# A change to a kernel

A Trainium2 kernel in raw Bass. Each change is traced through the code before it is run; then its result is given, and at the end why.

## The inputs

From the reference program:

~~~python
D_MODEL = 1024
BATCH = 1
SEQ = 128
DEPTH = 1
DEC_BATCH = 1
DEC_SEQ = 256
PAST_LEN = 128
GRID_W = 64
HY_WIDTH = D_MODEL // 4
RG_WIDTH = D_MODEL // 4
HG_WIDTH = D_MODEL // 4
RET_WIDTH = D_MODEL - HY_WIDTH - RG_WIDTH - HG_WIDTH
HY_ORDER = 2
HY_SHORT = 3
HY_EMB = 33
HY_BANDS = (HY_EMB - 1) // 2
HY_FFN = 64
HY_DECAY_TARGET = 1e-2
HY_DECAY_SHORT = 0.3
HY_DECAY_LONG = 1.5
RG_HEADS = 8
RG_HEAD_DIM = RG_WIDTH // RG_HEADS
RG_CONV = 4
RG_C = 8.0
HG_HEADS = 4
HG_DK = HG_WIDTH // HG_HEADS
HG_DV = HG_WIDTH // HG_HEADS
HG_CHUNK = 32
RET_HEADS = 4
RET_DH = RET_WIDTH // RET_HEADS
RET_CHUNK = 64
ROPE_BASE = 10000.0
N_EXPERTS = 16
N_GROUPS = 4
E_PER_GROUP = N_EXPERTS // N_GROUPS
TOP_K = 2
D_EXPERT = 512
N_MOD = 6
EPS = 1e-6
PROJ_SPLITS = ((HY_ORDER + 1) * HY_WIDTH, RG_WIDTH, RG_WIDTH,
               HG_WIDTH, HG_WIDTH, HG_WIDTH, HG_WIDTH, HG_WIDTH,
               RET_WIDTH, RET_WIDTH, RET_WIDTH, RET_WIDTH)
PROJ_WIDTH = sum(PROJ_SPLITS)
~~~

The reference program's inputs, by name, type and shape:

~~~text
x_prompt: float32 [1, 128, 1024]
x_sample: float32 [1, 256, 1024]
state_rglru: float32 [1, 1, 2, 256]
state_hgrn: float32 [1, 1, 2, 4, 64, 64]
state_ret: float32 [1, 1, 2, 4, 64, 64]
c: float32 [1, 1024]
c_ctx: float32 [1024]
norm1: float32 [1, 1024]
norm2: float32 [1, 1024]
norm_final: float32 [1024]
w_ada: float32 [1, 1024, 6144]
b_ada: float32 [1, 6144]
w_in: float32 [1, 1024, 3584]
w_out: float32 [1, 1024, 1024]
hy_conv_w: float32 [1, 3, 768]
hy_conv_b: float32 [1, 768]
hy_w1: float32 [1, 33, 64]
hy_b1: float32 [1, 64]
hy_w2: float32 [1, 64, 64]
hy_b2: float32 [1, 64]
hy_w3: float32 [1, 64, 1024]
hy_d: float32 [1, 2, 256]
rg_conv_w: float32 [1, 4, 256]
rg_conv_b: float32 [1, 256]
rg_wa: float32 [1, 2, 8, 32, 32]
rg_ba: float32 [1, 2, 256]
rg_wx: float32 [1, 2, 8, 32, 32]
rg_bx: float32 [1, 2, 256]
rg_lambda: float32 [1, 2, 256]
hg_lb: float32 [1, 2, 256]
hg_norm: float32 [1, 256]
ret_decay: float32 [1, 2, 4]
w_router: float32 [1024, 16]
router_bias: float32 [16]
w_gate: float32 [1, 16, 1024, 512]
w_up: float32 [1, 16, 1024, 512]
w_down: float32 [1, 16, 512, 1024]
~~~

## The kernel

This version passes the check below. Parts that the changes do not touch are left out, as marked.

~~~python
import math
from contextlib import ExitStack
import numpy as np
import concourse.bass as bass
from concourse import mybir
ALU = mybir.AluOpType
ACT = mybir.ActivationFunctionType
AX = mybir.AxisListType
F32 = mybir.dt.float32
I32 = mybir.dt.int32
U8 = mybir.dt.uint8
F16 = mybir.dt.float16
P = 128
D = 1024
KT = D // P
CTX, LAT = 128, 256
TOK = CTX + LAT
NT = TOK // P
# ... lines 19 to 22 left out
ROWS = 96
# ... lines 24 to 28 left out
HYC = 256
# ... lines 30 to 35 left out
NLEV = len(LEVELS) + 1
# ... lines 37 to 43 left out
def shape_constants():
# ... lines 45 to 55 left out
    put("sel12", np.repeat(np.eye(ADA_CHUNKS), 2, axis=1))
# ... lines 57 to 103 left out
    put("selc", np.repeat(pick, P, axis=1))
# ... lines 105 to 109 left out
    deltas = np.abs(np.linspace(np.log(1e-2) / 1.5, np.log(1e-2) / 0.3, HYC))
# ... lines 111 to 117 left out
    win = np.concatenate(wins, 0).reshape(NT, P, HYC).transpose(1, 0, 2).reshape(P, NT * HYC)
# ... lines 119 to 125 left out
def backbone_step(nc, cols, A, O):
# ... lines 127 to 129 left out
    NS = 3
# ... lines 131 to 134 left out
    with ctx:
# ... lines 136 to 163 left out
        hgn = sb("hgn", [P, HYC])
# ... lines 165 to 183 left out
        RGG = mb("RGG", [P, 2, TOK])
        HQ = mb("HQ", [P, 2 * TOK])
        HX = mb("HX", [P, 2, 2 * TOK])
        HK = mb("HK", [P, 2, 2 * TOK])
        HTOT = mb("HTOT", [P, 2, 6])
        TMH = mb("TMH", [P, NT, 2 * HYC])
        HF = mb("HF", [P, 3, 2, 2, HYC])
        HNY = mb("HNY", [1, 2, 2, HYC])
# ... lines 192 to 212 left out
        W = t_at(1536, 1536).rearrange("p (d n) -> p d n", d=2)
# ... lines 214 to 226 left out
        ZT = t_at(3584, 768).rearrange("p (t n) -> p t n", t=2)
# ... lines 228 to 234 left out
        hf = HF[:, :, :, :, :].rearrange("p u r o c -> p (u r o c)")
        mask_in = hf[:, 0:NLEV * 2 * P]
# ... lines 237 to 254 left out
        G2 = eb("G2", [P, 2, D])
        gw = eb("gw", [P, NT, 2])
        lst = eb("lst", [P, NT * E], I32)
        rows = eb("rows", [P, NT, 2], I32)
# ... lines 259 to 262 left out
        GR = eb("GR", [P, 3, NT * NG])
        PS = eb("PS", [P, NT * NG, 6])
        SEL = eb("SEL", [P, E, P], F16)
        h2tok = [xe[0], xe[1], ye[0]]
        YG = [slot[3 + k][:, :, :].rearrange("p k n -> p (k n)")[:, 0:NT * D].rearrange("p (j n) -> p j n", j=NT)
              for k in range(2)]
        SO = xeTa[:, 0].rearrange("p k n -> p (k n)")[:, 0:2 * NT * P].rearrange("p (i n) -> p i n", i=2 * NT)
        yp = [y[:, 0:2 * PACK].rearrange("p (h c) -> p h c", h=2) for y in ye]
        NF = he[:, :, :].rearrange("p a n -> p (a n)")
        moe.close()
        XR = x_in
        psum = ctx.enter_context(nc.psum_tensor("psum", [P, 8, 512], F32))
        filled = [sem(f"filled{b}") for b in range(8)]
        emptied = [sem(f"emptied{b}") for b in range(8)]
        loaded = [sem(f"loaded{i}") for i in range(2 * NS)]
# ... lines 278 to 284 stand in the diff
            "ho_var", "hq_exp", "ht_filled", "ht_ready", "hy_done", "late_in", "lev_arg", "lev_exp",
            "lev_ready", "kl_zero", "logits_exp", "mod1", "n2_ready", "n2_rstd", "n2_sq", "n2_var", "nf_in", "pads",
            "pool_step", "qd", "res_in", "rg_a", "rg_b", "rg_b2", "rg_r", "rgo", "ro_gexp", "ro_ready",
            "ro_rstd", "ro_var", "rope", "route", "rs_ready", "rtail", "sc_zero", "sel", "sel_used", "siluc",
            "siluc_exp", "sp_abs", "sp_in", "sp_ready", "state_out", "states0", "u_ready", "up_done",
            "vec_in", "x1", "x2", "x_in", "x_rstd", "x_sq", "x_var", "xc_ready", "xe0", "xe1", "xn_ready",
            "xt_filled", "xt_ready", "y_out0", "y_out1", "ya", "yb", "z1")}
        block = ctx.enter_context(nc.Block())
        uses = {}
        def claim(eng, key):
            n = len(uses)
            uses[key] = n
            if n >= 8:
                eng.wait_ge(emptied[n % 8], n // 8)
            return psum[:, n % 8, :]
# ... lines 300 to 307 left out
        def taken(eng, key):
            n = uses[key]
            eng.wait_ge(emptied[n % 8], n // 8 + 1)
# ... lines 311 to 345 left out
        def _(pe):
            mm = nc.tensor.matmul
            tr = nc.tensor.transpose
            pe.wait_ge(s["first_in"], 16)
# ... lines 350 to 363 left out
            def ada_post(n):
                ada_seen.append(n)
                taken(pe, ("ada", n))
                if n // 2 in (2, 5):
                    for c in range(2):
                        o = claim(pe, ("adag", n, c))
                        mm(o[:, :], C("selc")[:, tile(c)], modrow[:, n % 2, :], start=True, stop=False)
                        fill(mm(o[:, :], C("sel12")[0:ADA_CHUNKS, 2 * n:2 * n + 1].to_broadcast([ADA_CHUNKS, P]),
                                bada[:, :], start=False, stop=True), ("adag", n, c))
                else:
                    o = claim(pe, ("adac", n))
                    for q in range(4):
                        mm(o[:, 2 * q:2 * q + 2], modrow[:, n % 2, tile(q)], C("pick"), start=True, stop=False)
                        last = mm(o[:, 2 * q:2 * q + 2], bada[:, tile(q)], C("sel12")[0:ADA_CHUNKS, 2 * n:2 * n + 2],
                                  start=False, stop=True)
                    fill(last, ("adac", n))
            ada(0)
            pe.wait_ge(s["filt_in"], 16 * N_FILT)
# ... lines 382 to 384 left out
            ada_post(0)
# ... lines 386 to 389 left out
            ada_post(1)
# ... lines 391 to 397 left out
            ada_post(2)
            pe.wait_ge(s["const_in"], 16)
            pe.wait_ge(s["fsq_ready"], 1)
            for g, js in enumerate(((0,), (1, 2))):
                o = claim(pe, ("fss", g))
                for q in range(2):
                    for j in js:
                        for d in range(2):
                            last = mm(o[:, q * HYC:q * HYC + HYC], C("ones"), FSQ[q][:, j, d * HYC:d * HYC + HYC],
                                      start=(j == js[0] and d == 0), stop=(j == js[-1] and d == 1))
                fill(last, ("fss", g))
            ada_post(3)
# ... lines 410 to 427 left out
            for g, js in enumerate(((0,), (1, 2))):
                o = claim(pe, ("fn", g))
                for j in js:
                    last = mm(o[0:1, :], C("alt"), FS[:, j, :], start=(j == js[0]), stop=(j == js[-1]))
                fill(last, ("fn", g))
# ... lines 433 to 446 left out
            for kt in range(KT):
                taken(pe, ("xT", kt))
# ... lines 449 to 453 left out
            for lev in range(NLEV):
# ... lines 455 to 474 left out
                if 1 <= lev <= 6:
                    ada_post(3 + lev)
# ... lines 477 to 487 left out
            for d in range(2):
                taken(pe, ("kt", d))
# ... lines 490 to 496 left out
            for par in range(2):
                for d in range(2):
                    taken(pe, ("lev", NLEV - 1, d, par))
                taken(pe, ("lev2", NLEV - 1, par))
            for j in range(NT):
                o = claim(pe, ("ho", j))
                first = True
                if j == 1:
                    for d in range(2):
                        taken(pe, ("hU", d))
# ... lines 507 to 531 left out
            pe.wait_ge(s["bd_ready"], 16 * 16)
# ... lines 533 to 539 left out
            def spectra(n):
                for u in range(3):
                    o = claim(pe, ("V", n, u))
                    for r in range(2):
                        last = dft(o[:, r * HYC:r * HYC + HYC], u, r, lambda j: VT[:, j, :])
                    fill(last, ("V", n, u))
                for u in range(3):
                    taken(pe, ("V", n, u))
# ... lines 548 to 567 left out
            for j in range(NT):
                taken(pe, ("vt", 0, j))
# ... lines 570 to 572 left out
            for j in range(NT):
                taken(pe, ("vt", 1, j))
            spectra(1)
            for i in range(4):
                taken(pe, ("in", 5, i))
# ... lines 578 to 600 left out
            taken(pe, "rkt")
# ... lines 602 to 606 left out
            for par in range(2):
                taken(pe, ("rsc", par))
            for j in range(NT):
                o = claim(pe, ("ro", j))
                first = True
                if j == 1:
                    for h in range(4):
                        taken(pe, ("rsl", h))
# ... lines 615 to 636 left out
            for t in range(2):
                taken(pe, ("hm", t))
            w = [chunk(pe, ("out", n)) for n in range(2)]
            banks = {}
            for j in range(NT):
                for n in range(2):
                    banks[j, n] = claim(pe, ("out", n, j))
                    for kt in range(KT - 2):
                        mm(banks[j, n][:, :], hT[:, kt, tile(j)], w[n][:, kt, :], start=(kt == 0), stop=False)
            turn("rm", RO, "ro_ready", 1)
            for t in range(2):
                taken(pe, ("rm", t))
            for j in range(NT):
                for n in range(2):
                    for kt in (KT - 2, KT - 1):
                        last = mm(banks[j, n][:, :], hT[:, kt, tile(j)], w[n][:, kt, :], start=False, stop=(kt == KT - 1))
# ... lines 653 to 661 stand in the diff
                    last = tr(o[:, tile(j)], h2tok[j][:, tile(kt)], ident)
                fill(last, ("x2T", kt))
            for kt in range(KT):
                taken(pe, ("x2T", kt))
            o = claim(pe, "logits")
            for j in range(NT):
                for kt in range(KT):
                    last = mm(o[:, j * E:j * E + E], hT[:, kt, tile(j)], wr[:, kt, :], start=(kt == 0),
                              stop=(kt == KT - 1))
            fill(last, "logits")
            for j in range(NT):
                for half in range(2):
                    o = claim(pe, ("h2", j, half))
# ... lines 675 to 680 stand in the diff
                for i in range(j + 1):
                    mm(o[:, j * E:j * E + E], C("triu") if i == j else C("ones"), RT[:, 6, i, :],
                       start=(i == 0), stop=(i == j))
            for i in range(NT):
                last = mm(o[:, NT * E:NT * E + E], C("ones"), RT[:, 6, i, :], start=(i == 0), stop=(i == NT - 1))
            fill(last, "places")
            o = claim(pe, "lst")
            for j in range(NT):
                pe.wait_ge(s["sel"], j + 1)
                for e in range(E):
                    last = mm(o[:, e:e + 1], SEL[:, e, :], tokid16[:, j:j + 1], start=(j == 0 and e == 0),
                              stop=(j == NT - 1), skip_group_check=True)
                if j < NT - 1:
                    last.then_inc(s["sel_used"], 1)
# ... lines 695 to 726 left out
            def experts(it, first, last_pair):
                for p in range(2):
# ... lines 729 to 750 left out
                    down(1, w).then_inc(s["down_done"], 1)
# ... lines 752 to 780 left out
            def link(ins):
                count[0] += 1
                ins.then_inc(s[name], 1)
                eng.wait_ge(s[name], count[0])
            return link
        @block.sync
        def _(sp):
# ... lines 788 to 790 left out
            for i, (kind, n) in enumerate(PRE):
# ... lines 792 to 796 left out
                if i == 0:
                    for dst, src in vec_loads[:N_VEC // 2]:
                        sp.dma_start(dst, src, allow_slow_non_contiguous=True).then_inc(s["vec_in"], 16)
# ... lines 800 to 802 left out
                    sp.wait_ge(s["filt_in"], 16 * N_FILT)
                if i == 2:
                    sp.dma_start(const[:, FIRST:], A["const"][:, FIRST:]).then_inc(s["const_in"], 16)
                    sp.dma_start(mask_in, A["masks"]).then_inc(s["mask_in"], 16)
# ... lines 807 to 809 left out
                    sp.dma_start(hgn[:, :], A["hg_norm"].to_broadcast([P, HYC])).then_inc(s["late_in"], 16)
            def load_expert(e, p, k, it, signal=None):
                w = (A["w_gate"], A["w_up"], A["w_down"])[k]
                dst = slot[NS * p + k]
                src = w[0, e] if isinstance(e, int) else w[0, bass.ds(e, 1)].rearrange("o a b -> (o a) b")
                if k == 2:
                    dst = dst[:, :, :].rearrange("p k n -> p (k n)").rearrange("p (k d) -> p k d", d=D)
                    src = src.rearrange("(k p) d -> p k d", p=P)
                else:
                    dst = dst[:, :, :]
                    src = src.rearrange("(k p) f -> p k f", p=P)
                sp.dma_start(dst, src).then_inc(loaded[NS * p + k] if signal is None else signal, 16)
# ... lines 822 to 829 left out
            with sp.Fori(1, E // 2) as it:
                for p in range(2):
                    for k, what in enumerate(("gate_done", "up_done", "down_done")):
                        sp.wait_ge(s[what], 2 * it + p - 1)
                        load_expert(2 * it + p, p, k, it)
            with sp.If(further(sp) > 0):
                sp.wait_ge(s["down_done"], E)
                for k in range(3):
                    load_expert(sp.value_load(further_passes[0:1, 1:2], min_val=0, max_val=E - 1), 0, k, 0, s["o_w"])
                with sp.Fori(1, OVER) as o:
                    sp.wait_ge(s["o_down"], o)
                    e = sp.value_load(further_passes[0:1, bass.ds(o + 1, 1)], min_val=0, max_val=E - 1)
# ... lines 842 to 844 left out
        def _(pool):
# ... lines 846 to 849 left out
            def rstd(kind, dst, src):
                pool.wait_ge(s[kind + "_var"], 1)
                n = src.shape[-1]
                g.tensor_tensor(dst, src, mhalf[:, 0:n], ALU.pow).then_inc(s[kind + "_rstd"], 1)
# ... lines 854 to 861 left out
            pool.wait_ge(s["mask_in"], 16)
            g.tensor_copy(mask[:, :, :, :].rearrange("p l d q -> p (l d q)"), mask_in).then_inc(s["mask_ready"], 1)
# ... lines 864 to 877 left out
            for k, name in enumerate(("rg_wa", "rg_wx")):
                for q in range(4):
                    r = slice(q * 32, q * 32 + 32)
                    for d in range(2):
                        pool.dma_start(BD[r, d, k, :, q * 32:q * 32 + 32],
                                       A[name][0, d].rearrange("(t q) i j -> q i t j", q=4)[q]).then_inc(s["bd_ready"], 16)
            take(pool, ("rg", 1, 1, 1))
            pool.dma_start(XR[:, 0, :], A["x_prompt"][0]).then_inc(s["res_in"], 16)
            pool.dma_start(XR[:, 1:3, :], A["x_sample"][0].rearrange("(j p) d -> p j d", p=P)).then_inc(s["res_in"], 16)
# ... lines 887 to 896 left out
            for j in range(NT):
                for half in range(2):
                    taken(pool, ("h2", j, half))
            for j in range(NT):
                pool.dma_start(A["h2_rows"][tile(j), :], h2tok[j][:, :]).then_inc(s["h2_out"], 16)
            taken(pool, "lst")
            pool.wait_ge(s["h2_out"], 16 * NT)
            for n in range(E):
                if n >= 2:
                    pool.wait_ge(s["xt_filled"], n - 1)
                g.indirect_dma_start(out=xe[n % 2][0:ROWS, :], out_offset=None, in_=A["h2_rows"],
                                     in_offset=bass.IndirectOffsetOnAxis(ap=lst[0:ROWS, n:n + 1], axis=0)
                                     ).then_inc(s[f"xe{n % 2}"], 16)
            with pool.If(further(pool) > 0):
                for o in range(OVER):
                    pool.wait_ge(s["o_lst"], o + 1)
                    pool.wait_ge(s["xt_filled"], E) if o == 0 else pool.wait_ge(s["o_xt"], o)
                    g.indirect_dma_start(out=xe[0][0:ROWS, :], out_offset=None, in_=A["h2_rows"],
                                         in_offset=bass.IndirectOffsetOnAxis(ap=lsto[0:ROWS, o:o + 1], axis=0)
                                         ).then_inc(s["o_xe"], 16)
                pool.wait_ge(s["o_out"], 32 * OVER)
            for p in range(2):
                pool.wait_ge(s[f"y_out{p}"], 32 * E // 2)
# ... lines 920 to 926 stand in the diff
            link = steps(act, "act_step")
            a = nc.scalar.activation
            act.dma_start(const[:, 0:FIRST], A["const"][:, 0:FIRST]).then_inc(s["first_in"], 16)
            for dst, src in vec_loads[N_VEC // 2:]:
                act.dma_start(dst, src, allow_slow_non_contiguous=True).then_inc(s["vec_in"], 16)
            act.dma_start(w1[0:HY_EMB, :], A["hy_w1"][0]).then_inc(s["filt_in"], 16)
            act.dma_start(w2[0:HY_FFN, :], A["hy_w2"][0]).then_inc(s["filt_in"], 16)
            act.dma_start(w3[0:HY_FFN, :], A["hy_w3"][0]).then_inc(s["filt_in"], 16)
            act.dma_start(b12[0:HY_FFN, 0:1], A["hy_b1"].rearrange("b n -> n b"),
                          allow_slow_non_contiguous=True).then_inc(s["filt_in"], 16)
            act.dma_start(b12[0:HY_FFN, 1:2], A["hy_b2"].rearrange("b n -> n b"),
                          allow_slow_non_contiguous=True).then_inc(s["filt_in"], 16)
            act.dma_start(z_t[0:HY_EMB, :], A["z_table"]).then_inc(s["filt_in"], 16)
            act.dma_start(win, A["window"].rearrange("p (j n) -> p j n", j=NT)).then_inc(s["filt_in"], 16)
            taken(act, "vcols")
            a(sige[:, :], VC[:, 0:16], ACT.Exp, scale=-1.0).then_inc(s["siluc_exp"], 1)
            act.wait_ge(s["sp_in"], 1)
            link(a(sptmp[:, 0, :], SC16[:, :], ACT.Abs))
            a(sptmp[:, 1, :], sptmp[:, 0, :], ACT.Exp, scale=-1.0).then_inc(s["sp_abs"], 1)
# ... lines 946 to 949 left out
            def modrow_out(n):
                o = take(act, ("ada", n))
                if n >= 2:
                    take(act, ("adag", n - 2, 1) if (n - 2) // 2 in (2, 5) else ("adac", n - 2))
                give(a(modrow[:, n % 2, :], o[:, :], ACT.Copy), ("ada", n))
            def gate_out(n, dst):
                for c in range(2):
                    o = take(act, ("adag", n, c))
                    give(a(dst[:, c, (n % 2) * CW:(n % 2) * CW + CW], o[:, :], ACT.Copy), ("adag", n, c))
            modrow_out(0)
            act.wait_ge(s["fu_arg"], 1)
            a(fu[1][0:HY_FFN, :], fu[0][0:HY_FFN, :], ACT.Sin).then_inc(s["fu_sin"], 1)
            modrow_out(1)
            act.wait_ge(s["fu_arg"], 2)
            a(fu[1][0:HY_FFN, :], fu[0][0:HY_FFN, :], ACT.Sin).then_inc(s["fu_sin"], 1)
            modrow_out(2)
            modrow_out(3)
            for j in range(NT):
                for q in range(2):
                    taken(act, ("fh", j, q))
# ... lines 970 to 973 left out
            for g in range(2):
                taken(act, ("fss", g))
            a(FRS, FRS, ACT.Sqrt).then_inc(s["frs_sqrt"], 1)
            act.wait_ge(s["mod1"], 1)
            for kt in range(1, KT, 2):
                o = take(act, ("xT", kt))
                for c, r in ((0, slice(0, CTX)), (1, slice(CTX, TOK))):
                    last = a(hT[:, kt, r], o[:, r], ACT.Identity, scale=AB[:, 0, kt, c:c + 1], bias=MC[:, 0, kt, c:c + 1])
                give(last, ("xT", kt))
            for i in range(4):
                o = take(act, ("in", 2, i))
                dst = RGG[:, i, :] if i < 2 else HQ[:, (i - 2) * TOK:(i - 1) * TOK]
                give(a(dst, o[:, 0:TOK], ACT.Copy), ("in", 2, i))
            act.wait_ge(s["fs_ready"], 1)
            for i in range(4):
                o = take(act, ("in", 3, i))
                give(a(LF[:, i // 2, (i % 2) * TOK:(i % 2 + 1) * TOK], o[:, 0:TOK], ACT.Copy), ("in", 3, i))
            for i in range(4):
                taken(act, ("in", 3, i))
            link(a(W, LF, ACT.Abs))
            link(a(W, W, ACT.Exp, scale=-1.0))
            a(W, W, ACT.Ln, bias=1.0).then_inc(s["hg_abs"], 1)
            a(HK[:, :, :], LF, ACT.Exp).then_inc(s["hg_exp"], 1)
            for g in range(2):
                taken(act, ("fn", g))
            for i in (2, 3):
                taken(act, ("in", 2, i))
            a(QL[:, 0, :], HQ[:, :], ACT.Exp, scale=-1.0).then_inc(s["hq_exp"], 1)
            for j in range(NT):
                o = take(act, ("in", 4, j))
                give(a(TMH[:, j, :], o[:, :], ACT.Copy), ("in", 4, j))
            for n in (0, 1):
                for i in range(4):
                    o = take(act, ("in", n, i))
                    a(CU[:, 4 * n + i, SEG_C:SEG_C + CTX], o[:, 0:CTX], ACT.Copy)
                    give(a(CU[:, 4 * n + i, SEG_L:SEG_L + LAT], o[:, CTX:TOK], ACT.Copy), ("in", n, i))
            for lev in range(NLEV):
# ... lines 1011 to 1014 left out
                if 1 <= lev <= 6:
                    modrow_out(3 + lev)
                if lev in (2, 3):
                    gate_out(2 + lev, G1)
# ... lines 1019 to 1024 left out
            a(HGATE, TMH[:, :, HYC:2 * HYC], ACT.Exp, scale=-1.0).then_inc(s["ho_gexp"], 1)
            for j in range(NT):
                o = take(act, ("ho", j))
                give(a(HO[:, j, :], o[:, 0:HYC], ACT.Copy), ("ho", j))
            for i in range(4):
                o = take(act, ("in", 5, i))
                give(a(PR[:, i, :], o[:, 0:TOK], ACT.Copy, scale=1.0 if i < 2 else DH ** -0.5), ("in", 5, i))
            for j in range(NT):
                o = take(act, ("in", 6, j))
                give(a(TMR[:, j, :], o[:, :], ACT.Copy), ("in", 6, j))
            for t in range(2):
                o = take(act, ("hm", t))
                give(a(hT[:, 4 + t, :], o[:, 0:TOK], ACT.Copy), ("hm", t))
            act.wait_ge(s["gelu_arg"], 1)
            for d in range(2):
                for k in range(2):
                    for t in range(2):
                        o = take(act, ("rg", d, k, t))
                        c = 4 * k + 2 * d + t
                        give(a(RI[:, d, k, t, :], o[:, 0:RUN], ACT.Tanh, scale=0.5, bias=halfb[:, c:c + 1]),
                             ("rg", d, k, t))
            def vt_out(n):
                for j in range(NT):
                    o = take(act, ("vt", n, j))
                    give(a(VT[:, j, :], o[:, 0:HYC], ACT.Copy), ("vt", n, j))
            vt_out(0)
            for d in range(2):
                for t in range(2):
                    taken(act, ("rg", d, 0, t))
            for d in range(2):
                for t in range(2):
                    c = lamc[:, 2 * d + t:2 * d + t + 1]
                    a(RA[:, d, t, :], RI[:, d, 0, t, :], ACT.Exp, scale=c, bias=c)
                    last = a(RB[:, d, t, :], RI[:, d, 0, t, :], ACT.Tanh, scale=c, bias=c)
            last.then_inc(s["rg_a"], 1)
            a(HQ[:, :], HQ[:, :], ACT.Tanh, scale=math.sqrt(2.0 / math.pi)).then_inc(s["gelu_t"], 1)
            act.wait_ge(s["rg_b2"], 1)
            a(RB, RB, ACT.Sqrt, scale=-1.0).then_inc(s["rg_b"], 1)
# ... lines 1063 to 1065 left out
            for t in range(2):
                for d in range(2):
                    c = SC16[:, 12 + 2 * d + t:13 + 2 * d + t]
                    a(TAIL[:, d, t, :], cnt[:, 0:P] if d else cnt[:, P - 1::-1], ACT.Exp, scale=c)
                    last = a(EI[:, d, t, :], cnt[:, LAT:0:-1] if d else cnt[:, 1:LAT + 1], ACT.Exp, scale=c)
            last.then_inc(s["ei"], 1)
            for h in range(4):
                f, b = SC16[:, 4 + h:5 + h], SC16[:, 8 + h:9 + h]
                a(DEC[:, h, 0, :], C("dist_f"), ACT.Exp, scale=f)
                a(DTMP[:, h, :], C("dist_b"), ACT.Exp, scale=b)
                a(DEC[:, h, 1, :], C("dist_up"), ACT.Exp, scale=f)
                last = a(DEC[:, h, 2, :], C("dist_lo"), ACT.Exp, scale=b)
            last.then_inc(s["dec"], 1)
            act.wait_ge(s["rtail"], 1)
            a(RGATE, TMR[:, :, HYC:2 * HYC], ACT.Exp, scale=-1.0).then_inc(s["ro_gexp"], 1)
            o = take(act, "rkt")
            give(a(RKT.rearrange("p d t n -> p (d t n)"), o[:, :], ACT.Copy), "rkt")
            taken(act, "rU")
            act.wait_ge(s["rgo"], 1)
            for i, name in enumerate(("new_state_hgrn", "new_state_ret")):
                act.dma_start(O[name][0, 0].rearrange("d (t h) k v -> (h k) d t v", h=2), STO[:, 2 * i:2 * i + 2, :, :]
                              ).then_inc(s["state_out"], 16)
            act.dma_start(O["new_state_rglru"][0, 0].rearrange("d (t p) -> p d t", p=P),
                          RGO[:, :].rearrange("p (d t) -> p d t", d=2), allow_slow_non_contiguous=True).then_inc(s["state_out"], 16)
            for j in range(NT):
                o = take(act, ("ro", j))
                give(a(RO[:, j, :], o[:, 0:HYC], ACT.Copy), ("ro", j))
            for t in range(2):
# ... lines 1094 to 1107 stand in the diff
                    last = a(hT[:, kt, r], o[:, r], ACT.Identity, scale=AB[:, 1, kt, c:c + 1], bias=MC[:, 2, kt, c:c + 1])
                give(last, ("x2T", kt))
            for j in range(NT):
                for half in range(2):
                    o = take(act, ("h2", j, half))
                    give(a(h2tok[j][:, half * 512:half * 512 + 512], o[:, :], ACT.Copy), ("h2", j, half))
# ... lines 1114 to 1119 stand in the diff
                act.dma_start(rows.rearrange("r (h c) -> r h c", h=2)[:, :, 0:PACK], yp[p][0:ROWS, :, :]
                              ).then_inc(signal, 16)
                act.dma_start(rows.rearrange("(g r) (h c) -> r h g c", g=3, h=2)[:, :, :, PACK:CW],
                              yp[p][ROWS:P, :, :].rearrange("r h (g c) -> r h g c", g=3)).then_inc(signal, 16)
            def xt_out(n, p, it, lead):
                act.wait_ge(s["xt_filled"], n + 1)
                if not lead:
                    act.wait_ge(s["up_done"], n - 1)
                a(xeTa[:, p].rearrange("p (b k) n -> p b (k n)", b=2), psum[:, 0:2, 0:KT // 2 * ROWS], ACT.Copy
                  ).then_inc(s["xt_ready"], 1)
            def experts(it, first, last_pair):
                for p in range(2):
                    n = 2 * it + p
                    act.wait_ge(s["gate_done"], n + 1)
                    if not first:
                        act.wait_ge(s["ht_filled"], n - 1)
                    a(he[:, p, 0:PACK], psum[:, 2, 0:PACK], ACT.Exp, scale=-1.0).then_inc(s["g_exp"], 1)
                    if not (last_pair and p == 1):
                        xt_out(n + 1, 1 - p, it + p, first and p == 0)
                    act.wait_ge(s["down_done"], n + 1)
                    if not first:
                        act.wait_ge(s[f"y_out{p}"], 32 * it)
                    a(yp[p][:, 0, :], psum[:, 5, 0:PACK], ACT.Copy).then_inc(s["ya"], 1)
                    act.wait_ge(s["ya"], n + 1)
                    act.wait_ge(s["yb"], n + 1)
                    write_rows(n, p, s[f"y_out{p}"])
            xt_out(0, 0, 0, True)
            experts(0, True, False)
            with act.Fori(1, E // 2 - 1) as it:
                experts(it, False, False)
            experts(E // 2 - 1, False, True)
            with act.If(further(act) > 0):
                with act.Fori(0, OVER) as o:
                    act.wait_ge(s["o_xt"], o + 1)
                    a(xeTa[:, 0].rearrange("p (b k) n -> p b (k n)", b=2), psum[:, 0:2, 0:KT // 2 * ROWS], ACT.Copy
                      ).then_inc(s["o_xtr"], 1)
                    act.wait_ge(s["o_up"], o + 1)
                    a(he[:, 0, 0:PACK], psum[:, 2, 0:PACK], ACT.Exp, scale=-1.0).then_inc(s["o_exp"], 1)
# ... lines 1158 to 1173 stand in the diff
            v = nc.vector
            o = take(dve, "vcols")
            give(v.tensor_copy(VC[:, :], o[:, 0:NV]), "vcols")
            taken(dve, "vcols")
            dve.wait_ge(s["vec_in"], 16 * N_VEC)
            v.tensor_copy(SC16[:, 0:4], VC[:, VROWS["lam"]:VROWS["lam"] + 4]).then_inc(s["sp_in"], 1)
            v.tensor_scalar(halfb[:, :], VC[:, VROWS["rba"]:VROWS["rba"] + 8], 0.5, None, ALU.mult)
            dve.wait_ge(s["siluc_exp"], 1)
            link(v.memset(siluc[:, :, :], 0.0))
            link(v.tensor_scalar(sige[:, :], sige[:, :], 1.0, None, ALU.add))
            link(v.reciprocal(sige[:, :], sige[:, :]))
            v.tensor_tensor(siluc[:, :, 0:2].rearrange("p k c -> p c k"),
                            sige[:, :].rearrange("p (c k) -> p c k", c=2),
                            VC[:, 0:16].rearrange("p (c k) -> p c k", c=2), ALU.mult).then_inc(s["siluc"], 1)
# ... lines 1188 to 1206 left out
            def sine_arg(n):
# ... lines 1208 to 1210 left out
                taken(dve, ("fu", n))
# ... lines 1212 to 1221 left out
            dve.wait_ge(s["filt_in"], 16 * N_FILT)
# ... lines 1223 to 1226 left out
            for j in range(NT):
                for q in range(2):
                    o = take(dve, ("fh", j, q))
                    ins = v.tensor_tensor(FH[:, j, q, :, :], o[:, :].rearrange("p (d c) -> p d c", d=2),
                                          win[:, j, :].unsqueeze(1).to_broadcast([P, 2, HYC]), ALU.mult)
# ... lines 1232 to 1237 left out
            taken(dve, ("adac", 2))
            taken(dve, ("adac", 3))
# ... lines 1240 to 1255 left out
                            FH[:, :, :, 1, :].rearrange("p j o c -> p (j o) c"), ALU.add)
            v.tensor_tensor(FD.rearrange("p j (o c) -> p (j o) c", o=2),
                            FH[:, :, :, 0, :].rearrange("p j o c -> p (j o) c"),
                            FH[:, :, :, 1, :].rearrange("p j o c -> p (j o) c"), ALU.subtract).then_inc(s["fs_ready"], 1)
            modulate("xT", 0, range(0, KT, 2))
            dve.wait_ge(s["frs_sqrt"], 1)
            link(v.reciprocal(FRS, FRS))
            dve.wait_ge(s["mask_ready"], 1)
            for u in range(3):
                for r in range(2):
                    o = take(dve, ("fd", u, r))
                    give(v.tensor_tensor(HF[:, u, r].rearrange("p o c -> p (o c)"), o[:, :], FRS[:, min(u, 1), :],
                                         ALU.mult), ("fd", u, r))
            for g in range(2):
# ... lines 1270 to 1275 stand in the diff
            for d in range(2):
                dst = HX[:, 0, :] if d == 0 else W[:, 1, :]
                for t in range(2):
                    r = slice(t * TOK, t * TOK + TOK)
                    last = v.tensor_tensor_scan(dst[:, r], C("reset"), LF[:, d, r], 0.0, ALU.mult, ALU.add)
            link(last)
            wb = W[:, 1, :].rearrange("p (g n) -> p g n", n=P)
            xb = HX[:, 1, :].rearrange("p (g n) -> p g n", n=P)
            v.tensor_copy(HTOT[:, 0, :], HX[:, 0, :].rearrange("p (g n) -> p g n", n=P)[:, :, P - 1])
            v.tensor_copy(HTOT[:, 1, :], wb[:, :, P - 1])
            v.tensor_copy(xb[:, :, 1:P], wb[:, :, 0:P - 1])
            v.memset(xb[:, :, 0:1], 0.0)
            link(v.tensor_scalar(HK[:, :, :], HK[:, :, :], 1.0, None, ALU.add))
            v.reciprocal(HK[:, :, :], HK[:, :, :])
# ... lines 1290 to 1296 left out
            def conv(dst, src, taps, first, w, b, groups):
                n = PADW - (taps - 1)
                for k in range(taps):
                    for t in groups:
                        i_, o_ = src(t)[:, k:k + n], dst(t)[:, first:first + n]
# ... lines 1302 to 1312 left out
            for i in range(4):
                taken(dve, ("in", 0, i))
# ... lines 1315 to 1340 left out
            for i in range(4):
                taken(dve, ("in", 1, i))
# ... lines 1343 to 1382 left out
            def diagonals(o, dst):
                for half in range(2):
                    r = slice(half * 64, half * 64 + 64)
                    yield r, o[r, :, half * 64:half * 64 + 64], dst[r]
            for d in range(2):
                o = take(dve, ("hU", d))
                oo = o[:, :].rearrange("p (i t n) -> p i t n", i=2, t=2)
                for r, src, dst in diagonals(oo[:, 0], STO[:, d]):
                    v.tensor_copy(dst, src)
# ... lines 1392 to 1399 left out
            def head_norm(name, x, x2, gate, g_src, gain):
                n = x.shape[1] * 4
                for j in range(NT):
                    taken(dve, (name, j))
                link(v.tensor_tensor(x2, x, x, ALU.mult))
                link(v.tensor_reduce(stat[:, 0, 0:n], x2.rearrange("p j (h c) -> p (j h) c", c=64), AX.X, ALU.add))
# ... lines 1406 to 1416 left out
                v.tensor_tensor(x, x, gate, ALU.mult).then_inc(s[name + "_ready"], 1)
            dve.wait_ge(s["late_in"], 48)
            head_norm("ho", HO, HO2, HGATE, TMH[:, :, HYC:2 * HYC], hgn[:, :].unsqueeze(1).to_broadcast([P, NT, HYC]))
# ... lines 1420 to 1423 left out
            for d in range(2):
                for k in range(2):
                    for t in range(2):
                        taken(dve, ("rg", d, k, t))
# ... lines 1428 to 1458 left out
                                              RGG[:, :, a0:a1], ALU.mult, ALU.mult)
            last.then_inc(s["rgo"], 1)
            for n in range(2):
                for u in range(3):
                    o = take(dve, ("V", n, u))
                    m1, m2 = M1[:, u % 2], M2[:, u % 2]
                    if n == 1 and u == 0:
                        dve.wait_ge(filled[uses[("y", 0, 1)] % 8], uses[("y", 0, 1)] // 8 + 1)
                    re, im = HF[:, u, 0, n, :], HF[:, u, 1, n, :]
                    v.tensor_tensor(m1.rearrange("p (r c) -> p r c", r=2), o[:, :].rearrange("p (r c) -> p r c", r=2),
                                    re.unsqueeze(1).to_broadcast([P, 2, HYC]), ALU.mult)
                    last = v.tensor_tensor(m2.rearrange("p (r c) -> p r c", r=2),
                                           o[:, :].rearrange("p (r c) -> p r c", r=2),
                                           im.unsqueeze(1).to_broadcast([P, 2, HYC]), ALU.mult)
# ... lines 1473 to 1480 stand in the diff
                    o = take(dve, ("y", n, t))
                    for a0, a1, b0 in ((0, CTX, SEG_C), (CTX, TOK, SEG_L)):
                        z0 = U[:, t, b0:b0 + a1 - a0] if n == 0 else ZT[:, t, a0:a1]
                        last = v.scalar_tensor_tensor(M1.rearrange("p i n -> p (i n)")[:, t * TOK + a0:t * TOK + a1], z0,
                                                      col("hyd", 2 * n + t), o[:, a0:a1], ALU.mult, ALU.add)
                    give(last, ("y", n, t))
                    taken(dve, ("y", n, t))
                dst = ZT if n == 0 else hT[:, 0:2, :]
                for a0, a1, b0 in ((0, CTX, SEG_C), (CTX, TOK, SEG_L)):
                    last = v.tensor_tensor(dst[:, :, a0:a1], M1.rearrange("p i n -> p (i n)")[:, 0:2 * TOK].rearrange(
                        "p (t n) -> p t n", t=2)[:, :, a0:a1], U[:, 2 + 2 * n:4 + 2 * n, b0:b0 + a1 - a0], ALU.mult)
                last.then_inc(s["z1" if n == 0 else "hy_done"], 1)
            dve.wait_ge(s["hy_done"], 1)
            for i in range(4):
                o = take(dve, ("rope", i))
                give(v.tensor_tensor(PX[:, i, :], o[:, 0:LAT], C("sin"), ALU.mult), ("rope", i))
            for i in range(4):
                taken(dve, ("rope", i))
# ... lines 1499 to 1502 left out
            dve.wait_ge(s["ei"], 1)
# ... lines 1504 to 1509 left out
            dve.wait_ge(s["dec"], 1)
# ... lines 1511 to 1525 left out
            for d in range(2):
                for r, src, dst in diagonals(oo[:, d], STO[:, 2 + d]):
                    last = v.tensor_copy(dst, src)
            give(last, "rU")
            head_norm("ro", RO, RO2, RGATE, TMR[:, :, HYC:2 * HYC], None)
            dve.wait_ge(s["res_in"], 32)
            dve.wait_ge(s["state_out"], 48)
            for j in range(NT):
                for n in range(2):
                    o = take(dve, ("out", n, j))
                    c = slice(n * CW, n * CW + CW)
                    g1 = G1[:, min(j, 1), c]
                    give(v.tensor_tensor(h2tok[j][:, c], o[:, :], g1, ALU.mult), ("out", n, j))
                    taken(dve, ("out", n, j))
                    last = v.tensor_tensor(XR[:, j, c], XR[:, j, c], h2tok[j][:, c], ALU.add)
                last.then_inc(s["x1"], 1)
            def norm(name, outs, gain):
                dve.wait_ge(s[name + "_sq"], 1)
                v.tensor_scalar(stat[:, 0, 0:NT], stat[:, 2, 0:NT], 1.0 / D, EPS, ALU.mult, ALU.add
                                ).then_inc(s[name + "_var"], 1)
                dve.wait_ge(s[name + "_rstd"], 1)
                for j in range(NT):
                    if gain is None:
# ... lines 1549 to 1555 stand in the diff
            norm("n2", [h2tok[j][:, :] for j in range(NT)], None)
            modulate("x2T", 1, range(0, KT, 2))
            R = [RT[:, i] for i in range(12)]
            o = take(dve, "logits")
            mx = stat[:, 0, 0:NT]
            lg = o[:, 0:NT * E].rearrange("p (j e) -> p j e", j=NT)
            def over(a, n):
                return a.unsqueeze(2).to_broadcast([P, a.shape[1], n])
            link(v.tensor_reduce(mx, lg, AX.X, ALU.max))
            give(v.tensor_tensor(R[0], lg, over(mx, E), ALU.subtract), "logits")
            dve.wait_ge(s["logits_exp"], 1)
            link(v.tensor_reduce(mx, R[0], AX.X, ALU.add))
            link(v.reciprocal(mx, mx))
            link(v.tensor_tensor(R[0], R[0], over(mx, E), ALU.mult))
            link(v.tensor_tensor(R[1], R[0], rbias[:, :].unsqueeze(1).to_broadcast([P, NT, E]), ALU.add))
# ... lines 1571 to 1596 left out
            v.tensor_reduce(gw[:, :, 0], R[8], AX.X, ALU.add)
            link(v.tensor_reduce(gw[:, :, 1], R[9], AX.X, ALU.add))
            link(v.tensor_reduce(gm, gw[:, :, :], AX.X, ALU.add))
            link(v.reciprocal(gm, gm))
            link(v.tensor_tensor(gw[:, :, :], gw[:, :, :], over(gm, 2), ALU.mult))
# ... lines 1602 to 1605 left out
            taken(dve, "places")
# ... lines 1607 to 1628 left out
            for k in range(2):
                link(v.tensor_tensor(R[9], R[8], R[3 + k], ALU.mult))
                link(v.tensor_reduce(GR[:, 0, k * NT:k * NT + NT], R[9], AX.X, ALU.add))
                link(v.tensor_copy(rows[:, :, k], GR[:, 0, k * NT:k * NT + NT]))
# ... lines 1633 to 1640 left out
            def experts(it, first):
                for p in range(2):
# ... lines 1643 to 1653 left out
                    if not (first and p == 0):
                        dve.wait_ge(s["down_done"], n)
                    v.tensor_copy(heT[:, :, :].rearrange("p q n -> p (q n)"), psum[:, 4, 0:PACK]).then_inc(s["ht_ready"], 1)
                    dve.wait_ge(s["down_done"], n + 1)
# ... lines 1658 to 1663 left out
            with dve.If(further(dve) > 0):
# ... lines 1665 to 1672 left out
                    last.then_inc(s["o_sel"], 1)
                    dve.wait_ge(s["o_selm"], o + 1)
                    v.tensor_copy(lsto[:, o:o + 1], psum[:, 7, 0:1]).then_inc(s["o_lst"], 1)
                dve.wait_ge(s["y_out0"], 32 * E // 2)
                with dve.Fori(0, OVER) as o:
                    dve.wait_ge(s["o_exp"], o + 1)
                    v.tensor_scalar(he[:, 0, 0:PACK], he[:, 0, 0:PACK], 1.0, None, ALU.add).then_inc(s["o_h1"], 1)
                    dve.wait_ge(s["o_h1"], o + 1)
                    v.reciprocal(he[:, 0, 0:PACK], he[:, 0, 0:PACK]).then_inc(s["o_h2"], 1)
                    dve.wait_ge(s["o_h2"], o + 1)
                    v.tensor_tensor(he[:, 0, 0:PACK], he[:, 0, 0:PACK], psum[:, 2, 0:PACK], ALU.mult).then_inc(s["o_h3"], 1)
                    dve.wait_ge(s["o_h3"], o + 1)
                    v.tensor_tensor(he[:, 0, 0:PACK], he[:, 0, 0:PACK], psum[:, 3, 0:PACK], ALU.mult).then_inc(s["o_h"], 1)
                    dve.wait_ge(s["o_ht"], o + 1)
# ... lines 1687 to 1700 stand in the diff
N_FILT = 7
TURN_HI = 6.28125
TURN_LO = 2 * math.pi - 6.28125
PI_DOWN = 3.1415925
def kernel(**inputs):
    import concourse.bacc as bacc
    from concourse.bass_utils import run_bass_kernel_spmd as run
    nc = bacc.Bacc("TRN2", target_bir_lowering=False, num_devices=1)
    big, cols, z, win, masks = shape_constants()
    arrays, A, O = {}, {}, {}
    skip = ("hg_lb",)
    for name, a in list(inputs.items()) + [("const", big), ("z_table", z), ("window", win), ("masks", masks)]:
        if name in skip:
            continue
        a = np.ascontiguousarray(a)
        arrays[f"in_{name}"] = a
        A[name] = nc.dram_tensor(f"in_{name}", a.shape, mybir.dt.from_np(a.dtype), kind="ExternalInput").ap()
    outs = (("y_prompt", (1, CTX, D)), ("y_sample", (1, LAT, D)), ("new_state_rglru", (1, 1, 2, HYC)),
            ("new_state_hgrn", (1, 1, 2, 4, 64, 64)), ("new_state_ret", (1, 1, 2, 4, 64, 64)))
    for name, shape in outs:
        O[name] = nc.dram_tensor(f"out_{name}", shape, F32, kind="ExternalOutput").ap()
    A["h2_rows"] = nc.dram_tensor("h2_rows", (TOK, D), F32, kind="Internal").ap()
    A["y_rows"] = nc.dram_tensor("y_rows", ((E + OVER) * ROWS, D), F32, kind="Internal").ap()
    backbone_step(nc, cols, A, O)
    r = run(nc, [arrays], core_ids=[0])
    return tuple(r.results[0][f"out_{name}"] for name, _ in outs)
~~~

## The check

Each version is built for the chip and then run in the instruction-level simulator with its race detector on. The run must end, and the outputs must be finite and agree with the reference within bounds. A version can fail by a data race, a semaphore race, a deadlock, NaN or inf, wrong values, a read of memory that it has not written, or a refusal by the build. The simulator fills memory that was never written with NaN and refuses most reads of bytes that still belong to an earlier tile. The race detector takes semaphore waits and drains, with what follows from them, as order. Queue order serves between TensorE's matmuls and transposes, except in the row-tile case below; on another engine it does not order a compute instruction's write after an earlier compute instruction's read, whatever the distance. It also counts as data races, when nothing orders them, two engines on one PSUM bank and 32-partition quadrant, reads included; two matmuls from different row tiles of one tiling mode into one bank and quadrant; and two Pool instructions in which different Q7 cores both read or both write the same 16 partitions, the cores being counted from each operand's start partition. A wait on an engine's compute instruction covers its earlier compute instructions. Most reads of SBUF or PSUM bytes last written under another tensor's name are refused, padding included.

## Change 1, to the kernel above

~~~diff
--- before.py
+++ after.py
@@ -278,7 +278,7 @@
         s = {name: sem(name) for name in (
             "y_zero", "route2", "o_xe", "o_out", "o_lst", "o_sel", "o_selm", "o_step", "o_xt", "o_xtr", "o_w", "o_up", "o_h", "o_ht",
             "o_htr", "o_down", "o_exp", "o_y", "o_h1", "o_h2", "o_h3",
-            "act_step", "bd_ready", "first_in", "const_in", "mask_in", "mask_ready", "dec", "down_done", "dve_step", "ei", "filt_in", "fin_in",
+            "act_step", "bd_ready", "first_in", "const_in", "mask_in", "mask_ready", "dec", "down_done", "dve_step", "ei", "filt_in", "fin_in0", "fin_in1", "fin_in2", "fin_w",
             "fin_out", "fin_ready", "fin_rstd", "fin_sq", "fin_var", "frs_sqrt", "fs_ready", "fsq_ready",
             "fu_arg", "fu_sin", "g_exp", "gate_done", "gelu_arg", "gelu_t", "h1", "h2", "h2_out", "h3",
             "h_ready", "hg_abs", "hg_exp", "hg_qk", "hg_texp", "hg_tx", "ho_gexp", "ho_ready", "ho_rstd",
@@ -653,9 +653,7 @@
                     fill(last, ("out", n, j))
             ada(10)
             ada(11)
-            ada_post(10)
-            ada_post(11)
-            pe.wait_ge(s["n2_ready"], 1)
+            pe.wait_ge(s["n2_ready"], NT)
             for kt in range(KT):
                 o = claim(pe, ("x2T", kt))
                 for j in range(NT):
@@ -675,6 +673,8 @@
                     for q in range(4):
                         last = tr(o[:, tile(q)], hT[:, half * 4 + q, tile(j)], ident)
                     fill(last, ("h2", j, half))
+            ada_post(10)
+            ada_post(11)
             pe.wait_ge(s["route"], 1)
             o = claim(pe, "places")
             for j in range(NT):
@@ -920,7 +920,8 @@
             for j in range(NT):
                 for k in range(2):
                     g.indirect_dma_start(out=YG[k][:, j, :], out_offset=None, in_=A["y_rows"],
-                                         in_offset=bass.IndirectOffsetOnAxis(ap=rows[:, j, k:k + 1], axis=0)).then_inc(s["fin_in"], 16)
+                                         in_offset=bass.IndirectOffsetOnAxis(ap=rows[:, j, k:k + 1], axis=0)
+                                         ).then_inc(s[f"fin_in{j}"], 16)
             rstd("fin", stat[:, 1, 0:NT], stat[:, 0, 0:NT])
         @block.scalar
         def _(act):
@@ -1094,14 +1095,12 @@
                 o = take(act, ("rm", t))
                 give(a(hT[:, 6 + t, :], o[:, 0:TOK], ACT.Copy), ("rm", t))
             act.wait_ge(s["state_out"], 48)
-            modrow_out(10)
-            modrow_out(11)
-            gate_out(10, G2)
-            gate_out(11, G2)
             for j in range(NT):
                 act.wait_ge(s["x1"], j + 1)
                 last = a(h2tok[j][:, :], XR[:, j, :], ACT.Square, accum_out=stat[:, 2, j:j + 1])
             last.then_inc(s["n2_sq"], 1)
+            modrow_out(10)
+            modrow_out(11)
             for kt in range(1, KT, 2):
                 o = take(act, ("x2T", kt))
                 for c, r in ((0, slice(0, CTX)), (1, slice(CTX, TOK))):
@@ -1114,6 +1113,8 @@
                 if j == 0:
                     taken(act, "logits")
                     a(RT[:, 0], RT[:, 0], ACT.Exp).then_inc(s["logits_exp"], 1)
+            gate_out(10, G2)
+            gate_out(11, G2)
             def write_rows(block, p, signal):
                 rows = A["y_rows"][block * ROWS:(block + 1) * ROWS, :] if isinstance(block, int) else \
                     A["y_rows"][bass.ds(block * ROWS, ROWS), :]
@@ -1158,16 +1159,20 @@
                     act.wait_ge(s["o_y"], o + 1)
                     write_rows(o + E, 0, s["o_out"])
                     act.wait_ge(s["o_out"], 32 * o + 32)
+            for j in range(NT):
+                act.wait_ge(s[f"fin_in{j}"], 32)
+                a(YG[0][:, j, :], YG[0][:, j, :], ACT.Copy, scale=gw[:, j, 0:1]).then_inc(s["fin_w"], 1)
             act.dma_start(NF, A["norm_final"].rearrange("(o n) -> o n", o=1).to_broadcast([P, D])
                           ).then_inc(s["nf_in"], 16)
-            act.wait_ge(s["x2"], 1)
-            for j in range(NT):
+            for j in range(NT):
+                act.wait_ge(s["x2"], j + 1)
                 last = a(YG[1][:, j, :], XR[:, j, :], ACT.Square, accum_out=stat[:, 2, j:j + 1])
             last.then_inc(s["fin_sq"], 1)
-            act.wait_ge(s["fin_ready"], 1)
-            act.dma_start(O["y_prompt"][0], XR[:, 0, :]).then_inc(s["fin_out"], 16)
-            act.dma_start(O["y_sample"][0].rearrange("(j p) d -> p j d", p=P), XR[:, 1:3, :]).then_inc(s["fin_out"], 16)
-            act.wait_ge(s["fin_out"], 32)
+            for j in range(NT):
+                dst = O["y_prompt"][0] if j == 0 else O["y_sample"][0, (j - 1) * P:j * P, :]
+                act.wait_ge(s["fin_ready"], j + 1)
+                act.dma_start(dst, XR[:, j, :]).then_inc(s["fin_out"], 16)
+            act.wait_ge(s["fin_out"], 16 * NT)
         @block.vector
         def _(dve):
             link = steps(dve, "dve_step")
@@ -1270,6 +1275,8 @@
                 o = take(dve, ("fn", g))
                 give(v.tensor_tensor(HNY[0:1, g].rearrange("p o c -> p (o c)"), o[0:1, :], FRS[0:1, g, :], ALU.mult),
                      ("fn", g))
+            taken(dve, ("fn", 1))
+            link(v.memset(HF[0:1, 0:2, 1, :, :], 0.0))
             dve.wait_ge(s["hg_abs"], 1)
             dve.wait_ge(s["hg_exp"], 1)
             link(v.scalar_tensor_tensor(LF, LF, 0.0, W, ALU.min, ALU.subtract))
@@ -1473,8 +1480,7 @@
                     link(last)
                     if u < 2:
                         ny = HNY[0:1, u, n, :]
-                        v.tensor_tensor(m1[0:1, HYC:], o[0:1, HYC:], ny, ALU.mult)
-                        link(v.memset(m2[0:1, :], 0.0))
+                        link(v.tensor_tensor(m1[0:1, HYC:], o[0:1, HYC:], ny, ALU.mult))
                     v.tensor_tensor(Y[:, u, 0, :], m1[:, 0:HYC], m2[:, HYC:], ALU.subtract)
                     give(v.tensor_tensor(Y[:, u, 1, :], m1[:, HYC:], m2[:, 0:HYC], ALU.add), ("V", n, u))
                 for t in range(2):
@@ -1549,7 +1555,7 @@
                         last = v.tensor_scalar(outs[j], XR[:, j, :], stat[:, 1, j:j + 1], None, ALU.mult)
                     else:
                         last = v.scalar_tensor_tensor(outs[j], XR[:, j, :], stat[:, 1, j:j + 1], gain, ALU.mult, ALU.mult)
-                last.then_inc(s[name + "_ready"], 1)
+                    last.then_inc(s[name + "_ready"], 1)
             link(v.scalar_tensor_tensor(AB[:, 1], MC[:, 3], 1.0,
                                         VC[:, VROWS["norm2"]:VROWS["norm2"] + KT].unsqueeze(2).to_broadcast([P, KT, 2]),
                                         ALU.add, ALU.mult))
@@ -1687,14 +1693,12 @@
                     v.tensor_copy(heT[:, :, :].rearrange("p q n -> p (q n)"), psum[:, 4, 0:PACK]).then_inc(s["o_htr"], 1)
                     dve.wait_ge(s["o_down"], o + 1)
                     v.tensor_copy(yp[0], psum[:, 5:7, 0:PACK]).then_inc(s["o_y"], 1)
-            dve.wait_ge(s["fin_in"], 16 * 2 * NT)
-            for j in range(NT):
-                link(v.tensor_scalar(YG[0][:, j, :], YG[0][:, j, :], gw[:, j, 0:1], None, ALU.mult))
+            for j in range(NT):
+                dve.wait_ge(s["fin_w"], j + 1)
                 link(v.scalar_tensor_tensor(YG[0][:, j, :], YG[1][:, j, :], gw[:, j, 1:2], YG[0][:, j, :],
                                             ALU.mult, ALU.add))
                 link(v.tensor_tensor(YG[0][:, j, :], YG[0][:, j, :], G2[:, min(j, 1), :], ALU.mult))
-                last = v.tensor_tensor(XR[:, j, :], XR[:, j, :], YG[0][:, j, :], ALU.add)
-            last.then_inc(s["x2"], 1)
+                v.tensor_tensor(XR[:, j, :], XR[:, j, :], YG[0][:, j, :], ALU.add).then_inc(s["x2"], 1)
             dve.wait_ge(s["nf_in"], 16)
             norm("fin", [XR[:, j, :] for j in range(NT)], NF)
 N_VEC = 17
~~~

### Trace

1. Hunks in order.
- Names: `fin_in` becomes `fin_in0..2`, and `fin_w` is new.
- PE: `ada_post(10)` and `ada_post(11)` move from before x2T to after the h2 transposes. The `n2_ready` wait becomes NT = 3.
- Pool: each final gather raises `fin_in{j}`.
- ACT: `modrow_out(10/11)` moves after the Squares, and `gate_out(10/11, G2)` after the h2 copies.
- ACT tail: new `ACT.Copy` with `scale=gw[:, j, 0:1]`, a later `norm_final` DMA, `x2` waited per j, and three output DMAs.
- DVE: a memset of `HF[0:1, 0:2, 1]` after `taken(dve, ("fn", 1))`; the per-spectrum memset of `m2[0:1, :]` goes.
- DVE `norm`: one ready increment per j.
- DVE tail: the first multiply goes, it waits on `fin_w`, and `x2` is raised per j.

2. Bank order. Let O be the claim number of `("out", 0, 0)`. The out banks are O..O+5, and the two rm banks that `turn("rm", ...)` presumably claims are O+6 and O+7. ada 10 and 11 are O+8 and O+9. Before, adag took O+10..13, x2T O+14..21, logits O+22, h2 O+23..28, places O+29, lst O+30. After, x2T takes O+10..17, logits O+18, h2 O+19..24, adag O+25..28. places and lst keep O+29 and O+30, so every claim after them keeps its number.

3. Can PE stall on a claim that nobody empties? x2T 6 (O+16) needs ada 10 (O+8) emptied. ACT empties it in `modrow_out(10)`, placed after the Squares and before its x2T takes. The Squares need `x1`, which DVE raises from out banks filled before `ada(10)`. `modrow_out(10)` also needs `("adac", 8)` filled, done at lev 5; `("adac", 9)` is filled at lev 6. Then logits (O+18) needs x2T 0 emptied by DVE, and the last h2 (O+24) needs x2T 6. adag (10, 0) at O+25 needs x2T 7 from ACT, O+26 needs logits, given by DVE's subtract, and O+27 and O+28 need h2 (0, 0) and (0, 1), copied before `gate_out`. places needs h2 (1, 0) and lst h2 (1, 1). No cycle appears.

4. Is the wait for logits circular? ACT does `taken(act, "logits")` and the Exp inside j = 0 of the h2 loop, before either `gate_out`. DVE's routing therefore waits on nothing moved behind it. `route` is waited by PE after `ada_post(11)`, whose inputs are all served by step 3.

5. Moved reads. PE now reads `modrow`, `bada`, `selc` and `sel12` later. `modrow` half 0 is written by `modrow_out(10)`, and `ada_post` begins with `taken(pe, ("ada", n))`. No later printed writer of `modrow` exists. The allocations of `bada` and `modrow` are left out, so a reuse of their bytes cannot be judged. `const` is still read afterwards as `C("triu")`.

6. Do the expert banks start clear of adag? The experts write fixed banks. Formerly the last occupants were h2, places and lst; now adag holds four banks. PE's gate work in bank 2 onward presumably follows `xt_ready`, raised by ACT after both `gate_out`s, and that would cover banks 2 to 7. The first transposes go to banks 0 and 1. Pool's gather waits only for h2 and lst, so it does not carry `gate_out`. Whether PE waits for all banks there stands in omitted lines 695 to 726, and O modulo 8 cannot be formed. This stays open as a possible race that the printed lines do not show.

7. G2. ACT writes it in `gate_out`, ahead of all expert work. DVE reads it after `fin_w`, an ACT increment that covers earlier ACT instructions.

8. `n2_ready` now reaches 3, and PE waits for 3, so all `h2tok` rows are ready. Could ACT's x2T read `AB[:, 1]` too early? The linked write of AB stands outside the body of `norm` and before the call `norm("n2", ...)`, so it precedes the first increment.

9. HF. The fd products fill `HF[:, u, r]`, then the two fn gives follow on DVE. `taken(dve, ("fn", 1))` waits for the later give, which covers all earlier HF writes, so the memset is an ordered overwrite. It is linked, so later readers are safe. The mask staging in the same tensor was closed by `mask_ready`.

10. Is the arithmetic equal? For u = 0 and 1, row 0 of `m2` is `o * im` with im = 0, hence zero for finite o, as the removed memset gave. Row 0 of `m1[HYC:]` is overwritten with `o * ny` after `link(last)`, and is linked itself before Y. The `re` plane is r = 0 and untouched. HNY takes its values from the fn banks and FRS, not HF. For u = 2 nothing changes, since the memset spans `0:2`.

11. Final gathers. Two DMAs on `fin_in{j}` sum to 32, and ACT waits 32. The Trainium skill, DMA page, warns that intermediate counts tell nothing when DMAs share a semaphore; 32 is the full total, and no third DMA feeds that name. ACT then scales `YG[0][:, j, :]`. DVE waits `fin_w >= j+1`, which transitively covers the gather of `YG[1][:, j, :]` too.

12. Is the new Copy legal, and is gw ordered? The Trainium skill's ScalarE page allows a `[128,1]` pointer scale, and gw's slice is [P, 1] fp32 in SBUF. The page does not single out Copy against it. gw is DVE's routing result; ACT has waited `yb` through the experts, a later DVE increment. The value is gw0*Y0, as before.

13. Tail loop. For j = 0, DVE links the combine, links the G2 multiply, and adds into XR with x2 = 1. ACT waits 1, then Square overwrites `YG[1][:, 0, :]`, whose DVE read is complete. j = 1 and 2 run the same with x2 = 2 and 3. ACT's three Copies all precede its x2 waits and need only Pool, so there is no cycle. The `nf_in` DMA is issued after the Copies, and DVE waits for it only after its loop. `he` is idle by then, since ACT has waited the last `down_done` and, where the further passes run, their last `o_y`.

14. Outputs. `norm("fin")` starts after `fin_sq`, so every Square has read XR. It raises `fin_ready` 1, 2, 3. ACT sends `XR[:, j, :]` after j+1; rows (j-1)*128 to j*128 stay inside 256. The last wait is 48 for three DMAs. Later DVE writes touch other j.

15. Weighing. Nothing printed fails. The riskiest new access is ACT's late read of the adag banks against the first expert transposes (step 6); `xt_ready` closes it for banks 2 to 7, if PE's gate work waits on it, but the line for banks 0 and 1 is unseen. The riskiest printed one, DVE's read of `YG[1]` without its own DMA wait, is closed by `act.wait_ge(s[f"fin_in{j}"], 32)` ahead of `fin_w`. The forecast is a pass, with a PSUM race as the main alternative.

Verdict before the run: it passes the check (chance of passing: 77 in 100).

### Result

The version passed the check.

## Why change 1 passed

A near version failed with a data race:

~~~text
RaceCondition: Single-core race (core 0)
WRITE(HF) without proper synchronization with prior op WRITE(HF) which is DVE instruction #73, but this WRITE is only synchronized with DVE instructions through #71.
Prior Instruction I-3708 : DVE TensorTensor wait:S[filled4]>=4 out=[dt.float32@HF_set+512:[[3072, 128], [1, 512]]] in=[dt.float32@psum_set+2048:[[4096, 128], [1, 512]], dt.float32@G1_set:[[2048, 128], [1, 512]]] op=AluOpType.mult  update:S[emptied4]++1
Current Instruction I-3721 : DVE Memset out=[dt.float32@HF_set+512:[[3072, 1], [1024, 2], [1, 512]]] mode=Const constant=0  update:S[dve_step]++1
~~~

From that version to this one:

~~~diff
--- before.py
+++ after.py
@@ -1276,4 +1276,5 @@
                 give(v.tensor_tensor(HNY[0:1, g].rearrange("p o c -> p (o c)"), o[0:1, :], FRS[0:1, g, :], ALU.mult),
                      ("fn", g))
+            taken(dve, ("fn", 1))
             link(v.memset(HF[0:1, 0:2, 1, :, :], 0.0))
             dve.wait_ge(s["hg_abs"], 1)
~~~

The weak spot is the new `link(v.memset(HF[0:1, 0:2, 1, :, :], 0.0))`. It overwrites row 0 of `HF[:, u, 1]` for u = 0 and 1. Just before, on the same engine, `v.tensor_tensor(HF[:, u, r]..., FRS[:, min(u, 1), :], ALU.mult)` wrote those bytes. The two `("fn", g)` gives stand between and write only HNY. By the check's rules, DVE queue order alone does not order these two writes.

The line that keeps it right is `taken(dve, ("fn", 1))`. It waits on `emptied` for a give issued after every HF product, and a wait on an engine's compute instruction covers its earlier compute instructions. The memset therefore follows all of them.

The near version lacks only that line. Its message names the pair: a TensorTensor writing `HF_set+512` over 128 partitions, and the Memset at `HF_set+512` on one partition with step 1024 and count 2. The memset was "only synchronized with DVE instructions through #71", while the product was #73. Offset 512 with 512 elements is u = 0, r = 1.

With that order, a zero `im` row makes row 0 of `m2` zero for finite spectra, so the removed memset of `m2[0:1, :]` is not needed, and `link` covers the `ny` product before Y reads it.

On a chip. No chip run of this version is shown, and a pass in the simulator leaves that open.

The trace in hindsight. The forecast was right. Step 9 decided it: it names `taken(dve, ("fn", 1))` and says why waiting on the later give covers all HF writes; the near version's run confirms that this line is needed. Step 15 then ranks other accesses as riskiest and does not mention HF.

Recounted: x2T at O+10 to 17, logits O+18, h2 O+19 to 24, adag O+25 to 28, places O+29; `fin_in{j}` totals 32; `fin_out` totals 48.

Steps 2, 5 and 6 rest partly on left-out lines: the claims inside `turn`, the allocation of `modrow` and `bada`, and the first expert transposes. The pass settles the open doubt of step 6 on banks 0 and 1 for the simulator only; which line closes it is not printed.

To carry over. When a memset is added over part of a buffer that the same VectorE queue has just written, look for a semaphore wait on a VectorE compute instruction at or after the last such write, or an explicit drain; neighbouring program order does not serve under this checker.
